# A change to a kernel

A Trainium2 kernel in Tile. Each change is traced through the code before it is run; then its result is given, and at the end why.

## The inputs

From the reference program:

~~~python
D_MODEL = 2048
BATCH = 1
SEQ = 256
DEPTH = 2
N_A_LAYERS = DEPTH // 2
N_B_LAYERS = DEPTH - N_A_LAYERS
NSA_HEADS = 16
NSA_KV_HEADS = 4
NSA_GROUP = NSA_HEADS // NSA_KV_HEADS
NSA_HEAD_DIM = D_MODEL // NSA_HEADS
CMP_BLOCK = 32
CMP_STRIDE = 16
CMP_HIDDEN = 4 * NSA_HEAD_DIM
SEL_BLOCK = 64
SEL_TOPK = 16
WINDOW = 512
FORCE_SCORE = 1.0e4
NSA_IN_COLS = NSA_HEADS * NSA_HEAD_DIM + 6 * NSA_KV_HEADS * NSA_HEAD_DIM + 3 * NSA_HEADS
DIFF_HEADS = 16
DIFF_KV_HEADS = 4
DIFF_GROUP = DIFF_HEADS // DIFF_KV_HEADS
DIFF_HEAD_DIM = D_MODEL // (2 * DIFF_HEADS)
DIFF_KV_COLS = DIFF_KV_HEADS * 2 * DIFF_HEAD_DIM * 2
D_FF = 4 * D_MODEL
ROPE_THETA = 500000.0
ROPE_FRACTION = 4
Q_BLOCK = 128
NORM_EPS = 1e-6
kernel_name = "yoco_nsa_diffattn_hybrid"
_drawn_inputs = setup_inputs
def setup_inputs(seed: int = 0) -> dict:
    key = jax.random.key(seed)
    ks = jax.random.split(key, 20)
    f32 = jnp.float32
    nrm = lambda k, shape, s: jax.random.normal(k, shape, f32) * s
    dk, d = NSA_HEAD_DIM, DIFF_HEAD_DIM
    return {
        "x": nrm(ks[0], (BATCH, SEQ, D_MODEL), 1.0),
        "attn_norm_g": 1.0 + nrm(ks[1], (DEPTH, D_MODEL), 0.02),
        "mlp_norm_g": 1.0 + nrm(ks[2], (DEPTH, D_MODEL), 0.02),
        "final_norm_g": 1.0 + nrm(ks[3], (D_MODEL,), 0.02),
        "nsa_w_in": nrm(ks[4], (N_A_LAYERS, D_MODEL, NSA_IN_COLS), D_MODEL ** -0.5),
        "nsa_cmp_pos": nrm(ks[5], (N_A_LAYERS, 2, CMP_BLOCK, dk), 0.1),
        "nsa_cmp_w1": nrm(ks[6], (N_A_LAYERS, 2, CMP_BLOCK * dk, CMP_HIDDEN), (CMP_BLOCK * dk) ** -0.5),
        "nsa_cmp_w2": nrm(ks[7], (N_A_LAYERS, 2, CMP_HIDDEN, dk), CMP_HIDDEN ** -0.5),
        "nsa_w_out": nrm(ks[8], (N_A_LAYERS, D_MODEL, D_MODEL), D_MODEL ** -0.5),
        "kv_norm_g": 1.0 + nrm(ks[9], (D_MODEL,), 0.02),
        "kv_w_shared": nrm(ks[10], (D_MODEL, DIFF_KV_COLS), D_MODEL ** -0.5),
        "diff_w_q": nrm(ks[11], (N_B_LAYERS, D_MODEL, 2 * DIFF_HEADS * d), D_MODEL ** -0.5),
        "diff_lambda": nrm(ks[12], (N_B_LAYERS, 4, d), 0.1),
        "diff_subln_g": 1.0 + nrm(ks[13], (N_B_LAYERS, 2 * d), 0.02),
        "diff_w_out": nrm(ks[14], (N_B_LAYERS, DIFF_HEADS * 2 * d, D_MODEL), D_MODEL ** -0.5),
        "mlp_w_up": nrm(ks[15], (DEPTH, D_MODEL, D_FF), D_MODEL ** -0.5),
        "mlp_w_down": nrm(ks[16], (DEPTH, D_FF, D_MODEL), D_FF ** -0.5),
    }
def setup_inputs(seed=0):
    import zlib
    import numpy as np
    out = dict(_drawn_inputs(seed))
    spreads = {}
    factors = {'attn_norm_g': 6.256, 'final_norm_g': 2.935, 'kv_norm_g': 6.159, 'diff_subln_g': 7.152}
    for name, (base, spread) in spreads.items():
        noise = np.random.default_rng([zlib.crc32(name.encode()), seed]).standard_normal(out[name].shape)
        drawn = base * np.exp(spread * noise) if base else spread * noise
        out[name] = __import__('jax').numpy.asarray(drawn.astype(out[name].dtype))
    for name, factor in factors.items():
        out[name] = (out[name] * factor).astype(out[name].dtype)
    return out
~~~

## The kernel

This version passes the check below.

~~~python
import heapq
import math
from contextlib import ExitStack
import concourse.bass as bass
import concourse.tile as tile
from concourse import mybir
from concourse._compat import with_exitstack
F32 = mybir.dt.float32
F32R = mybir.dt.float32r
AF = mybir.ActivationFunctionType
ALU = mybir.AluOpType
AX = mybir.AxisListType
P = 128
S = 256
D = 2048
NH = 16
DFF = 8192
EPS = 1e-6
NEG = -3.0e38
FLOOR = -1.0e38
WAIT_A = (2.0, 12.5, 4.0, 1.5, 7.0)
WAIT_B = (1.0, 8.5, 5.0, 5.5, 9.0, 7.0)
LAMBDA_INIT = 0.8 - 0.6 * math.exp(-0.3 * 1)
@with_exitstack
def kernel_body(
    ctx: ExitStack,
    tc: tile.TileContext,
    x_in: bass.AP,
    attn_norm_g: bass.AP,
    mlp_norm_g: bass.AP,
    final_norm_g: bass.AP,
    nsa_w_in: bass.AP,
    nsa_cmp_pos: bass.AP,
    nsa_cmp_w1: bass.AP,
    nsa_cmp_w2: bass.AP,
    nsa_w_out: bass.AP,
    kv_norm_g: bass.AP,
    kv_w_shared: bass.AP,
    diff_w_q: bass.AP,
    diff_lambda: bass.AP,
    diff_subln_g: bass.AP,
    diff_w_out: bass.AP,
    mlp_w_up: bass.AP,
    mlp_w_down: bass.AP,
    consts: bass.AP,
    out: bass.AP,
):
    nc = tc.nc
    cp = ctx.enter_context(tc.tile_pool(name="cp", bufs=1))
    sm = ctx.enter_context(tc.tile_pool(name="sm", bufs=2))
    sb = ctx.enter_context(tc.tile_pool(name="sb", bufs=2))
    pp = ctx.enter_context(tc.tile_pool(name="pp", bufs=2, space=bass.MemoryType.PSUM))
    uid = [0]
    def name(s):
        uid[0] += 1
        return f"{s}_{uid[0]}"
    BUFS = dict(raw=4, wh=4, wl=4, big=4, kv=4, q=3, qth=2, qtl=2, sa=2, sbt=2,
                psh=1, psl=1, pwh=1, pwl=1,
                ss=2, rs=2, rb=1, nrs=1, mx=3, den=3, sq=2)
    SMALL = ("ss", "rs", "nrs", "mx", "den", "sq")
    def T(shape, tag, dt=F32):
        return (sm if tag in SMALL else sb).tile(shape, dt, tag=tag, name=name(tag), bufs=BUFS[tag])
    PB = dict(acc=4, tp=4)
    def PT(tag):
        return pp.tile([P, 512], F32, tag=tag, name=name(tag), bufs=PB[tag])
    clock = [0.0]
    tasks = []
    seq = [0]
    class Task:
        def __init__(self, gen):
            self.gen = gen
            self.done = False
    def put(task, delay):
        seq[0] += 1
        heapq.heappush(tasks, (clock[0] + delay, seq[0], task))
    def spawn(gen, delay=0.0):
        task = Task(gen)
        put(task, delay)
        return task
    def step():
        _, _, task = heapq.heappop(tasks)
        try:
            put(task, next(task.gen))
        except StopIteration:
            task.done = True
    def tick():
        if tasks and tasks[0][0] <= clock[0]:
            step()
    def drain(*todo):
        for task in todo:
            while not task.done:
                clock[0] = max(clock[0], tasks[0][0])
                step()
    class Slots:
        def __init__(self, n):
            self.n = n
        def take(self):
            while self.n == 0:
                yield 0.3
            self.n -= 1
        def give(self):
            self.n += 1
    s_q, s_s, s_p, s_o = Slots(2), Slots(2), Slots(1), Slots(1)
    def mm(o, l, r, start, stop, shared=False):
        nc.tensor.matmul(o, lhsT=l, rhs=r, start=start, stop=stop, skip_group_check=shared)
        clock[0] += max(o.shape[-1], 256) / 2400.0
    def transpose(o, i, idn):
        nc.tensor.transpose(o, i, idn)
        clock[0] += 0.11
    def mm3(o, lh, ll, rh, rl, start, stop):
        mm(o, lh, rh, start, False)
        mm(o, lh, rl, False, False)
        mm(o, ll, rh, False, stop)
    def split(h, l, src, scale=None):
        if scale is None:
            nc.scalar.activation(h, src, AF.Copy)
            nc.vector.tensor_tensor(l, src, h.bitcast(F32), ALU.subtract)
        else:
            nc.scalar.activation(h, src, AF.Copy, scale=scale)
            nc.vector.scalar_tensor_tensor(l, src, scale, h.bitcast(F32), ALU.mult, ALU.subtract)
    ctx.enter_context(tc.manual_schedule(engines={mybir.EngineType.PE, mybir.EngineType.SP}))
    cst = cp.tile([P, 640], F32, name="cst")
    ident = cst[:, 0:128]
    cmask = cst[:, 128:384]
    vmask = cst[:, 384:448]
    cm2 = cmask.rearrange("p (a q) -> p a q", a=2)
    cosA = cst[:, 448:512].rearrange("p (t r) -> p t r", t=2)
    sinA = cst[:, 512:576].rearrange("p (t r) -> p t r", t=2)
    cosB = cst[:, 576:608].rearrange("p (t r) -> p t r", t=2)
    sinB = cst[:, 608:640].rearrange("p (t r) -> p t r", t=2)
    grow_a = T([32, P], "psh")
    nc.scalar.dma_start(grow_a, attn_norm_g.rearrange("l (k p) -> (l k) p", p=P))
    nc.scalar.dma_start(ident, consts[:, 0:128])
    x = [cp.tile([P, 2, 512], F32, name=f"x{c}") for c in range(4)]
    xv = x_in[0].rearrange("(t p) c -> p t c", p=P)
    nc.gpsimd.dma_start(cst[:, 128:640], consts[:, 128:640])
    grow = T([P, P], "psl")
    nc.vector.memset(grow, 0.0)
    nc.gpsimd.dma_start(grow[0:32, :], mlp_norm_g.rearrange("l (k p) -> (l k) p", p=P))
    nc.gpsimd.dma_start(grow[32:48, :], kv_norm_g.rearrange("(k p) -> k p", p=P))
    nc.gpsimd.dma_start(grow[48:49, :], diff_subln_g)
    nc.gpsimd.dma_start(grow[64:128, :], nsa_cmp_pos[0].rearrange("j l d -> (j l) d"))
    gates = cp.tile([P, 2, 48], F32, name="gates")
    gcol = cp.tile([P, 32], F32, name="gcol")
    gcol2 = cp.tile([P, P], F32, name="gcol2")
    pcol = gcol2[:, 64:128]
    lnh = cp.tile([P, 2], F32, name="lnh")
    nc.gpsimd.memset(lnh, -0.5)
    warm = cp.tile([P, 2], F32, name="warm")
    nc.scalar.activation(warm, lnh, AF.Exp)
    def g_attn(layer, k):
        return gcol[:, layer * 16 + k:layer * 16 + k + 1]
    def g_mlp(layer, k):
        return gcol2[:, layer * 16 + k:layer * 16 + k + 1]
    def g_kv(k):
        return gcol2[:, 32 + k:33 + k]
    plan = []
    def add_units(w, rows, c0):
        for r in rows:
            plan.append(w[r * 512:(r + 1) * 512, c0:c0 + 512])
    win = nsa_w_in[0]
    for c in (4, 5):
        add_units(win, range(4), c * 512)
    order_c = [(6, 0, 0), (7, 0, 4), (8, 1, 0), (9, 1, 4)]
    for c, j, u0 in order_c:
        for u in range(4):
            add_units(win, [u], c * 512)
            add_units(nsa_cmp_w1[0, j], [u0 + u], 0)
    for c in range(4):
        add_units(win, range(4), c * 512)
    def out_order():
        return ([(0, 0), (1, 0), (0, 1), (1, 1), (2, 0), (2, 1), (3, 0), (3, 1)] + [(2, 2), (3, 2), (0, 2), (1, 2)]
                + [(c, 3) for c in range(4)])
    OUT_FIRST = {(c, 0) for c in range(4)} | {(c, 2) for c in range(4)} | {(2, 3), (3, 3)}
    OUT_LAST = {(c, 1) for c in range(4)} | {(2, 2), (3, 2)} | {(c, 3) for c in range(4)}
    for c, g in out_order():
        add_units(nsa_w_out[0], [g], c * 512)
    def down_order(last):
        if not last:
            return [(c, u) for c in range(4) for u in range(4)]
        return ([(c, u) for c in range(2) for u in range(4)] + [(c, u) for c in (2, 3) for u in range(3)]
                + [(2, 3), (3, 3)])
    def mlp_plan(layer):
        for G in range(4):
            for c in range(4):
                add_units(mlp_w_up[layer], range(4), G * 2048 + c * 512)
            for c, u in down_order(layer == 1 and G == 3):
                add_units(mlp_w_down[layer], [4 * G + u], c * 512)
    mlp_plan(0)
    for c in range(2):
        add_units(kv_w_shared, range(4), c * 512)
    for c in range(4):
        add_units(diff_w_q[0], range(4), c * 512)
    for c, g in out_order():
        add_units(diff_w_out[0], [g], c * 512)
    mlp_plan(1)
    raws = {}
    units = {}
    pos = dict(raw=0, split=0, use=0)
    def issue_raw():
        i = pos["raw"]
        if i >= len(plan):
            return
        pos["raw"] += 1
        hv = []
        for hf in range(2):
            r = T([P, 2, 512], "raw")
            nc.sync.dma_start(r, plan[i][hf * 256:(hf + 1) * 256].rearrange("(k p) c -> p k c", p=P))
            hv.append(r)
        raws[i] = hv
    def issue_split():
        i = pos["split"]
        if i >= len(plan):
            return
        pos["split"] += 1
        us = []
        for r in raws.pop(i):
            h = T([P, 2, 512], "wh", F32R)
            l = T([P, 2, 512], "wl", F32R)
            split(h, l, r)
            us.append((h, l))
        units[i] = us
    def advance():
        with tc.high_priority():
            while pos["raw"] < min(len(plan), pos["use"] + 4):
                issue_raw()
            while pos["split"] < min(len(plan), pos["use"] + 2):
                issue_split()
    def next_unit():
        advance()
        i = pos["use"]
        pos["use"] += 1
        return units.pop(i)
    def unit_mm(us, ps, lhs, start, stop, ts_=(0, 1)):
        for kk in range(4):
            wh, wl = us[kk // 2]
            h, l = lhs(kk)
            for t in ts_:
                ts = slice(t * P, (t + 1) * P)
                mm3(ps[t], h[:, ts], l[:, ts], wh[:, kk % 2, :], wl[:, kk % 2, :],
                    start and kk == 0, stop and kk == 3)
                tick()
    def new_stats():
        return T([P, 2, 4], "ss"), T([P, 2], "rs")
    def stat_tile(ss, c, t):
        junk = T([P, 512], "sa")
        nc.scalar.activation(junk, x[c][:, t, :], AF.Square, accum_out=ss[:, t, c:c + 1])
    def stat_chunk(ss, c):
        for t in range(2):
            stat_tile(ss, c, t)
    def finish_stats(ss, rs):
        nc.vector.tensor_reduce(rs, ss, AX.X, ALU.add)
        nc.vector.tensor_scalar(rs, rs, 1.0 / D, EPS, ALU.mult, ALU.add)
        nc.gpsimd.tensor_tensor(rs, rs, lnh[:, 0:rs.shape[1]], ALU.pow)
    def xt_chunk(c, sets):
        for pr in range(2):
            if pr:
                yield 0.8
            tp = PT("tp")
            for kk in range(2):
                k = pr * 2 + kk
                for t in range(2):
                    transpose(tp[:, kk * 256 + t * P:kk * 256 + (t + 1) * P],
                                        x[c][:, t, k * P:(k + 1) * P], ident)
            for gf, xt in sets:
                for kk in range(2):
                    k = c * 4 + pr * 2 + kk
                    split(xt[k // 8][:, k % 8, 0, :], xt[k // 8][:, k % 8, 1, :],
                          tp[:, kk * 256:(kk + 1) * 256], gf(k))
    def new_xt(early=False):
        if early:
            ts = [T([P, 4224], "big", F32R) for _ in range(2)]
            return [t[:, 120:4216].rearrange("p (k s q) -> p k s q", k=8, s=2) for t in ts]
        return [T([P, 8, 2, S], "big", F32R) for _ in range(2)]
    def rope(dst, src, n, rot, ct, stb):
        h = rot // 2
        sv = src.rearrange("p t (n d) -> p t n d", n=n)
        dv = dst.rearrange("p t (n d) -> p t n d", n=n)
        b = T([P, 2, n, rot], "rb")
        for t in range(2):
            nc.gpsimd.tensor_tensor(b[:, t, :, 0:h], sv[:, t, :, h:rot],
                                    stb[:, t, None, 0:h].to_broadcast([P, n, h]), ALU.mult)
            nc.gpsimd.tensor_tensor(b[:, t, :, h:rot], sv[:, t, :, 0:h],
                                    stb[:, t, None, h:rot].to_broadcast([P, n, h]), ALU.mult)
        rv = dv[:, :, :, 0:rot]
        nc.gpsimd.tensor_tensor(rv, sv[:, :, :, 0:rot], ct[:, :, None, :].to_broadcast([P, 2, n, rot]), ALU.mult)
        nc.gpsimd.tensor_tensor(rv, rv, b, ALU.add)
    def evac_tok(ps, rs):
        o = T([P, 2, 512], "q")
        for t in range(2):
            nc.scalar.activation(o[:, t, :], ps[t], AF.Copy, scale=rs[:, t:t + 1])
        return o
    def transpose_k(src, th, tl):
        for pr in range(2):
            if pr:
                yield 0.8
            tp = PT("tp")
            for hh in range(2):
                for t in range(2):
                    h = pr * 2 + hh
                    transpose(tp[:, hh * 256 + t * P:hh * 256 + (t + 1) * P],
                              src[:, t, h * P:(h + 1) * P], ident)
            hs = slice(2 * pr, 2 * pr + 2)
            split(th[:, hs], tl[:, hs], tp.rearrange("p (h t q) -> p h t q", h=2, t=2))
    def split_v(ps, rs, vh, vl):
        for t in range(2):
            split(vh[:, t, :], vl[:, t, :], ps[t], rs[:, t:t + 1])
    def new_kv(*shape):
        return T([P, *shape], "kv", F32R)
    with tc.high_priority():
        for c in range(4):
            if c == 0:
                for t in range(2):
                    nc.sync.dma_start(x[c][:, t, :], xv[:, t, c * 512:(c + 1) * 512])
            else:
                nc.sync.dma_start(x[c], xv[:, :, c * 512:(c + 1) * 512])
            if c < 2:
                issue_raw()
    tp = PT("tp")
    transpose(tp[:, 0:32], grow_a, ident[0:32, 0:32])
    nc.vector.tensor_copy(gcol, tp[:, 0:32])
    gsub = cp.tile([P, 1], F32, name="gsub")
    def late_columns():
        tp = PT("tp")
        transpose(tp[:, 0:128], grow, ident)
        nc.vector.tensor_copy(gcol2, tp[:, 0:128])
        nc.vector.tensor_scalar(gsub, gcol2[:, 48:49], 1.0 - LAMBDA_INIT, None, ALU.mult)
        yield 0.0
    ss, rs = new_stats()
    xt = new_xt()
    xts = [spawn(xt_chunk(c, [(lambda k: g_attn(0, k), xt)]), 5.5 * c - 2.0) for c in range(4)]
    drain(xts[0])
    nrs = T([P, 2], "nrs")
    spawn(late_columns(), 10.0)
    gw = T([P, 16, 48], "q")
    def xlhs(h, l, base):
        return lambda kk: (h[:, base + kk, :], l[:, base + kk, :])
    def xtlhs(xt, base):
        return lambda kk: (xt[(base + kk) // 8][:, (base + kk) % 8, 0, :], xt[(base + kk) // 8][:, (base + kk) % 8, 1, :])
    def proj(xt, between=None, before=None):
        ps = [PT("acc"), PT("acc")]
        for u in range(4):
            if before is not None:
                drain(before[u])
                tick()
            unit_mm(next_unit(), ps, xtlhs(xt, 4 * u), u == 0, u == 3)
            if between is not None:
                between(u)
        return ps
    def make_X(tok, X, j):
        yield 2.0
        ya = [T([P, 16, 4, 15], "q") for _ in range(2)]
        for pr in range(2):
            if pr:
                yield 1.5
            tp = PT("tp")
            for hh in range(2):
                for t in range(2):
                    h = pr * 2 + hh
                    transpose(tp[:, hh * 256 + t * P:hh * 256 + (t + 1) * P],
                                        tok[:, t, h * P:(h + 1) * P], ident)
            tv = tp.rearrange("p (h q) -> p h q", h=2)
            for a in range(2):
                src = tv[:, :, 16 * a:16 * a + 240].rearrange("p h (n b) -> p b h n", b=16)
                pb = pcol[:, j * 32 + 16 * a:j * 32 + 16 * a + 16]
                nc.vector.tensor_tensor(ya[a][:, :, 2 * pr:2 * pr + 2, :], src,
                                        pb[:, :, None, None].to_broadcast([P, 16, 2, 15]), ALU.add)
        for a in range(2):
            split(X[:, 16 * a:16 * a + 16, 0:60], X[:, 16 * a:16 * a + 16, 60:120],
                  ya[a].rearrange("p b h n -> p b (h n)"))
    def load_gw():
        nc.sync.dma_start(gw, win[:, 5120:5168].rearrange("(k p) c -> p k c", p=P))
        yield 0.0
    spawn(load_gw(), 8.0)
    X, tX = [], []
    for j in range(2):
        ps = proj(xt, before=None if j else xts)
        if j == 0:
            for c in range(4):
                stat_chunk(ss, c)
            finish_stats(ss, rs)
            nc.vector.tensor_scalar(nrs, rs, -1.0, None, ALU.mult)
        tok = evac_tok(ps, rs)
        X.append(T([P, 32, 120], "big", F32R))
        tX.append(spawn(make_X(tok, X[j], j)))
    gwp = [T([P, 8, 96], tag, F32R) for tag in ("wh", "wl")]
    for i in range(2):
        split(gwp[i][:, :, 0:48], gwp[i][:, :, 48:96], gw[:, 8 * i:8 * i + 8, :])
    def make_gates():
        ps = PT("tp")
        for k in range(16):
            w = gwp[k // 8][:, k % 8, :]
            mm(ps[0:96, 0:256], w, xt[k // 8][:, k % 8, 0, :], k == 0, False)
            mm(ps[0:96, 0:256], w, xt[k // 8][:, k % 8, 1, :], False, k == 15)
        z = T([96, 256], "psh")
        nc.scalar.activation(z, ps[0:96, 0:256], AF.Copy)
        yield 1.0
        tp = PT("tp")
        for t in range(2):
            transpose(tp[:, t * 96:(t + 1) * 96], z[:, t * P:(t + 1) * P], ident[0:96, 0:96])
        tv = tp[:, 0:192].rearrange("p (t c) -> p t c", t=2)
        nc.scalar.activation(gates, tv[:, :, 48:96], AF.Copy)
        nc.vector.tensor_tensor(gates, gates, tv[:, :, 0:48], ALU.add)
        for t in range(2):
            nc.scalar.activation(gates[:, t, :], gates[:, t, :], AF.Exp, scale=nrs[:, t:t + 1])
        nc.vector.tensor_scalar(gates, gates, 1.0, None, ALU.add)
        nc.vector.reciprocal(gates, gates)
        gc = gates.rearrange("p t (h b) -> p t h b", b=3)[:, :, :, 0]
        nc.vector.tensor_scalar(gc, gc, 4.0, None, ALU.mult)
    tG = spawn(make_gates())
    drain(tG)
    w2t = T([P, 2, 4, P], "q")
    w2 = [w2t[:, j] for j in range(2)]
    for j in range(2):
        nc.gpsimd.dma_start(w2[j], nsa_cmp_w2[0, j].rearrange("(k p) d -> p k d", p=P))
    kch = cp.tile([P, P], F32R, name="kch")
    kcl = cp.tile([P, P], F32R, name="kcl")
    vcs = cp.tile([P, 4, P], F32R, name="vcs")
    def cmp_units(j, cps, first):
        def f(u):
            drain(tX[j])
            us = next_unit()
            for kk in range(4):
                l = first * 4 + u * 4 + kk
                wh, wl = us[kk // 2]
                mm(cps[0:120, :], X[j][:, l, :], wh[:, kk % 2, :], l == 0, False)
                mm(cps[0:120, :], X[j][:, l, :], wl[:, kk % 2, :], False, l == 31)
                tick()
        return f
    def compress_tail(cps, j):
        hs = T([120, 512], "sa")
        nc.scalar.activation(hs, cps[0:120, :], AF.Copy)
        yield 1.5
        tp = PT("tp")
        for k in range(4):
            transpose(tp[:, k * 120:(k + 1) * 120], hs[:, k * P:(k + 1) * P],
                                ident[0:120, 0:120])
        tv = tp[:, 0:480].rearrange("p (k c) -> p k c", k=4)
        u = T([P, 4, 60], "pwh")
        v = T([P, 4, 60], "pwl")
        nc.scalar.activation(v, tv[:, :, 60:120], AF.Copy)
        nc.vector.tensor_tensor(u, tv[:, :, 0:60], v, ALU.add)
        nc.gpsimd.tensor_tensor(v, u, u, ALU.mult)
        nc.vector.tensor_scalar(v, v, 0.044715, 1.0, ALU.mult, ALU.add)
        nc.gpsimd.tensor_tensor(v, v, u, ALU.mult)
        nc.scalar.activation(v, v, AF.Tanh, scale=math.sqrt(2.0 / math.pi))
        nc.vector.tensor_scalar(v, v, 1.0, None, ALU.add)
        gel = T([P, 4, 4, 32], "psh")
        nc.vector.memset(gel, 0.0)
        nc.gpsimd.tensor_tensor(gel.rearrange("p k h n -> p (k h) n")[:, :, 0:15],
                                u.rearrange("p k (h n) -> p (k h) n", n=15),
                                v.rearrange("p k (h n) -> p (k h) n", n=15), ALU.mult)
        gvs = []
        if j == 1:
            for h, tag in enumerate(("sa", "sa", "psl", "pwh")):
                gv = T([P, 4, 4, 32], tag)
                nc.gpsimd.tensor_copy(gv, gel[:, :, h, None, :].to_broadcast([P, 4, 4, 32]))
                gvs.append(gv)
        yield 10.0 if j == 0 else 16.0
        if j == 0:
            tp = PT("tp")
            for k in range(4):
                mm(tp[:, 0:128], w2[0][:, k, :], gel[:, k].rearrange("p h n -> p (h n)"), k == 0, k == 3)
            split(kch, kcl, tp[:, 0:128], half)
        else:
            tp = PT("tp")
            for h in range(4):
                gv = gvs[h]
                for k in range(4):
                    mm(tp[:, h * P:(h + 1) * P], gv[:, k].rearrange("p r n -> p (r n)"),
                       w2[1][:, k, :], k == 0, k == 3)
            vf = vcs.rearrange("p h d -> p (h d)")
            nc.scalar.activation(vf, tp, AF.Copy, scale=half)
            for r in (slice(32, 64), slice(96, 128)):
                nc.vector.scalar_tensor_tensor(vf[r], tp[r], half[r], vf[r].bitcast(F32), ALU.mult, ALU.subtract)
    half = cp.tile([P, 1], F32, name="half")
    nc.gpsimd.memset(half, 0.5)
    def project_k(ps, th, tl):
        t_ = evac_tok(ps, rs)
        rope(t_, t_, 4, 32, cosA, sinA)
        yield 6.0
        yield from transpose_k(t_, th, tl)
    ready = []
    kkh, kkl = new_kv(4, 4, P), new_kv(4, 4, P)
    vvh, vvl = new_kv(2, 2, 512), new_kv(2, 2, 512)
    for j in range(2):
        cps = PT("acc")
        ps = proj(xt, cmp_units(j, cps, 0))
        ready.append(spawn(project_k(ps, kkh[:, :, j::2, :], kkl[:, :, j::2, :])))
        tick()
        ps = proj(xt, cmp_units(j, cps, 4))
        split_v(ps, rs, vvh[:, j], vvl[:, j])
        ready.append(spawn(compress_tail(cps, j)))
        tick()
    oth, otl = T([P, 16, 256], "big", F32R), T([P, 16, 256], "big", F32R)
    scA = 128 ** -0.5
    def nsa_head(hd, qr, qo):
        g, i = hd // 4, hd % 4
        yield from s_q.take()
        tp = PT("tp")
        for s_, src in ((0, qr), (2, qo)):
            for t in range(2):
                transpose(tp[:, (s_ + t) * P:(s_ + t + 1) * P], src[:, t, i * P:(i + 1) * P], ident)
        qh = T([P, 4, P], "qth", F32R)
        ql = T([P, 4, P], "qtl", F32R)
        split(qh.rearrange("p a q -> p (a q)"), ql.rearrange("p a q -> p (a q)"), tp)
        yield WAIT_A[0]
        yield from s_s.take()
        A = PT("tp")
        mm3(A, qh[:, 3, :], ql[:, 3, :], kkh[:, g], kkl[:, g], True, True)
        B = PT("tp")
        mm3(B[:, 0:256], qh[:, 2, :], ql[:, 2, :], kkh[:, g, 0:2], kkl[:, g, 0:2], True, True)
        n = slice(g * 32, (g + 1) * 32)
        mm3(B[:, 256:288], qh[:, 0, :], ql[:, 0, :], kch[:, n], kcl[:, n], True, True)
        mm3(B[:, 288:320], qh[:, 1, :], ql[:, 1, :], kch[:, n], kcl[:, n], True, True)
        s_q.give()
        sA = T([P, 512], "sa")
        sB = T([P, 576], "sbt")
        sc = sB[:, 256:512].rearrange("p (t r n) -> p t r n", t=2, r=4)
        mx = T([P, 6], "mx")
        den = T([P, 6], "den")
        sv = sA.rearrange("p (a q) -> p a q", a=4)
        Av = A.rearrange("p (a q) -> p a q", a=4)
        spec = [
            (1, sB[:, 0:128], B[:, 0:128], cmask[:, 128:256], 1),
            (2, sB[:, 128:256], B[:, 128:256], cmask[:, 128:256], 2),
            (0, sB[:, 512:544], B[:, 256:288], vmask[:, 0:32], 0),
            (3, sB[:, 544:576], B[:, 288:320], vmask[:, 32:64], 0),
            (4, sv[:, 0::2, :], Av[:, 0::2, :], cm2, 1),
            (5, sv[:, 1::2, :], Av[:, 1::2, :], cm2, 2),
        ]
        for ix, so, si, mk, _ in spec:
            nc.vector.tensor_tensor_reduce(so, si, mk, 1.0, FLOOR, ALU.add, ALU.max, mx[:, ix:ix + 1])
        nc.vector.tensor_scalar(mx, mx, -scA, None, ALU.mult)
        es = []
        for ix, so, si, mk, br in spec:
            if br == 0:
                so, eo = so[:, None, :].to_broadcast([P, 4, 32]), sc[:, ix // 3]
            else:
                eo = so
            es.append((ix, eo))
            nc.scalar.activation(eo, so, AF.Exp, bias=mx[:, ix:ix + 1], scale=scA, accum_out=den[:, ix:ix + 1])
        nc.vector.tensor_scalar(den, den, 1e-30, None, ALU.max)
        nc.vector.reciprocal(den, den)
        dv = den.rearrange("p (t b) -> p t b", t=2)
        nc.vector.tensor_tensor(dv, dv, gates[:, :, hd * 3:hd * 3 + 3], ALU.mult)
        for ix, eo in es:
            nc.vector.tensor_scalar(eo, eo, den[:, ix:ix + 1], None, ALU.mult)
        yield WAIT_A[1]
        yield from s_p.take()
        pts = []
        for br, srcs in enumerate((
            (sB[:, 0:128], sA[:, 0:128], sB[:, 256:384], sB[:, 384:512]),
            (sB[:, 128:256], sA[:, 128:256], sA[:, 384:512], sA[:, 256:384]),
        )):
            tp = PT("tp")
            for s_, src in enumerate(srcs):
                transpose(tp[:, s_ * P:(s_ + 1) * P], src, ident)
            ph = T([P, 512], ("psh", "pwh")[br], F32R)
            pl = T([P, 512], ("psl", "pwl")[br], F32R)
            if br == 0:
                nc.scalar.activation(ph, tp, AF.Copy)
                nc.vector.tensor_tensor(pl[:, 0:256], tp[:, 0:256], ph[:, 0:256].bitcast(F32), ALU.subtract)
                lo = ph[64:128, 256:512]
                nc.vector.tensor_tensor(lo, tp[64:128, 256:512], lo.bitcast(F32), ALU.subtract)
            else:
                split(ph, pl, tp)
            pts.append((ph, pl))
        s_s.give()
        yield WAIT_A[2]
        o = PT("tp")
        ds = slice(g * P, (g + 1) * P)
        (ph, pl), (wph, wpl) = pts
        mm3(o[:, 0:256], vvh[:, 0, 0, ds], vvl[:, 0, 0, ds], ph[:, 0:256], pl[:, 0:256], True, False)
        mm(o[:, 0:256], vcs[:, g, :], ph[:, 256:512], False, False)
        mm3(o[:, 0:256], vvh[:, 1, 0, ds], vvl[:, 1, 0, ds], wph[:, 0:256], wpl[:, 0:256], False, False)
        mm3(o[:, 128:256], vvh[:, 1, 1, ds], vvl[:, 1, 1, ds], wph[:, 256:384], wpl[:, 256:384], False, False)
        mm3(o[:, 128:256], vvh[:, 0, 1, ds], vvl[:, 0, 1, ds], wph[:, 384:512], wpl[:, 384:512], False, True)
        s_p.give()
        split(oth[:, hd, :], otl[:, hd, :], o[:, 0:256])
    line = []
    def heads(fn, g, space, *args):
        while len(line) < 4 * g:
            yield 0.5
        for i in range(4):
            line.append(spawn(fn(g * 4 + i, *args)))
            yield space
    for g in range(4):
        ps = proj(xt)
        qr = evac_tok(ps, rs)
        qo = T([P, 2, 512], "q")
        for t in range(2):
            nc.scalar.activation(qo[:, t].rearrange("p (n d) -> p n d", d=128)[:, :, 32:128],
                                 ps[t].rearrange("p (n d) -> p n d", d=128)[:, :, 32:128],
                                 AF.Copy, scale=rs[:, t:t + 1])
        rope(qo, qr, 4, 32, cosA, sinA)
        if g == 0:
            drain(*ready)
        spawn(heads(nsa_head, g, WAIT_A[3], qr, qo), WAIT_A[4])
    def out_proj(oth, otl, sets, ss):
        done = []
        pss = {}
        for c, g in out_order():
            while len(line) < 4 * g + 4:
                clock[0] = max(clock[0], tasks[0][0])
                step()
            drain(*line[4 * g:4 * g + 4])
            if (c, g) in OUT_FIRST:
                pss[c] = [PT("acc"), PT("acc")]
            ps = pss[c]
            unit_mm(next_unit(), ps, xlhs(oth, otl, 4 * g), (c, g) in OUT_FIRST, (c, g) in OUT_LAST)
            if (c, g) in OUT_LAST:
                for t in range(2):
                    nc.vector.tensor_tensor(x[c][:, t, :], x[c][:, t, :], ps[t], ALU.add)
            if g == 3:
                done.append(spawn(xt_chunk(c, sets()), 3.5))
                stat_chunk(ss, c)
        line.clear()
        return done
    def up_unit(us, ps, xt, k0):
        for pair in range(2):
            for kk in range(4):
                wh, wl = us[kk // 2]
                k = k0 + kk
                both = xt[k // 8][:, k % 8].rearrange("p s q -> p (s q)")
                for b in (2 * pair, 2 * pair + 1):
                    bs = slice(b * P, (b + 1) * P)
                    mm(ps[b], wh[:, kk % 2, bs], both, k == 0, False)
                    mm(ps[b][:, 0:S], wl[:, kk % 2, bs], both[:, 0:S], False, k == 15)
                tick()
    def mlp(layer, xt, rs, last_hook, before):
        r2 = T([P, 2], "nrs")
        nc.vector.tensor_tensor(r2, rs, rs, ALU.mult)
        for G in range(4):
            hid = []
            for c in range(4):
                ps = [PT("acc" if c % 2 == 0 else "tp") for _ in range(4)]
                for u in range(4):
                    if G == 0 and c == 0:
                        drain(before[u])
                        tick()
                    up_unit(next_unit(), ps, xt, 4 * u)
                r = T([P, 4, S], "q")
                h = new_kv(2, 4, S)
                for b in range(4):
                    nc.scalar.activation(r[:, b, :], ps[b][:, S:2 * S], AF.Copy)
                    nc.vector.tensor_tensor(r[:, b, :], r[:, b, :], ps[b][:, 0:S], ALU.add)
                    nc.vector.scalar_tensor_tensor(r[:, b, :], r[:, b, :], 0.0, r[:, b, :], ALU.max, ALU.mult)
                    split(h[:, 0, b, :], h[:, 1, b, :], r[:, b, :])
                hid.append(h)
            def residual(c, t):
                nc.vector.scalar_tensor_tensor(x[c][:, t, :], pss[c][t], r2[:, t:t + 1], x[c][:, t, :],
                                               ALU.mult, ALU.add)
            pss = {}
            final = layer == 1 and G == 3
            kept = {}
            for c, u in down_order(final):
                if u == 0:
                    tag = "tp" if c >= 2 and G < 3 else "acc"
                    pss[c] = [PT(tag), PT(tag)]
                lhs = xlhs(hid[u][:, 0], hid[u][:, 1], 0)
                if final and c >= 2 and u == 3:
                    kept[c] = (next_unit(), lhs)
                    continue
                unit_mm(next_unit(), pss[c], lhs, u == 0, u == 3)
                if u == 3:
                    for t in range(2):
                        residual(c, t)
                    if G == 3:
                        last_hook(c)
            if final:
                for t in range(2):
                    for c in (2, 3):
                        unit_mm(kept[c][0], pss[c], kept[c][1], False, True, (t,))
                        residual(c, t)
                        stat_tile(ssf, c, t)
                    finish_tile(t)
    ss, rs2 = new_stats()
    box = {}
    def sets_mlp(layer):
        def f():
            if "xt" not in box:
                box["xt"] = new_xt(True)
            return [(lambda k: g_mlp(layer, k), box["xt"])]
        return f
    done = out_proj(oth, otl, sets_mlp(0), ss)
    finish_stats(ss, rs2)
    mxt = box.pop("xt")
    ssd, rsd = new_stats()
    def hook0(c):
        if "kv" not in box:
            box["kv"] = new_xt()
            box["dq"] = new_xt()
        xts.append(spawn(xt_chunk(c, [(g_kv, box["kv"]), (lambda k: g_attn(1, k), box["dq"])]), 3.5))
        stat_chunk(ssd, c)
    xts = []
    mlp(0, mxt, rs2, hook0, done)
    finish_stats(ssd, rsd)
    lamt = T([P, 256], "sbt")
    nc.gpsimd.dma_start(lamt, diff_lambda.rearrange("b f d -> b (f d)").to_broadcast([P, 256]))
    lv = lamt.rearrange("p (a b d) -> p a b d", a=2, b=2)
    lp = T([P, 2, 64], "pwl")
    nc.vector.tensor_tensor(lp, lv[:, :, 0, :], lv[:, :, 1, :], ALU.mult)
    lam2 = cp.tile([P, 2], F32, name="lam2")
    nlam = cp.tile([P, 1], F32, name="nlam")
    nc.vector.tensor_reduce(lam2, lp, AX.X, ALU.add)
    nc.scalar.activation(lam2, lam2, AF.Exp)
    nc.vector.tensor_tensor(nlam, lam2[:, 1:2], lam2[:, 0:1], ALU.subtract)
    nc.vector.tensor_scalar(nlam, nlam, -LAMBDA_INIT, None, ALU.add)
    kxt, dxt = box.pop("kv"), box.pop("dq")
    ps = proj(kxt, before=xts)
    t_ = evac_tok(ps, rsd)
    rope(t_, t_, 8, 16, cosB, sinB)
    dkh, dkl, dv = new_kv(4, 4, P), new_kv(4, 4, P), new_kv(2, 4, 2, P)
    for d in (dkh, dkl):
        for cc in range(2):
            r = slice(64 - cc * 64, 128 - cc * 64)
            nc.gpsimd.memset(d[r, :, cc::2, :].bitcast(F32), 0.0)
    def diff_keys():
        for pr in range(2):
            if pr:
                yield 0.8
            tp = PT("tp")
            for hh in range(2):
                for t in range(2):
                    h = pr * 2 + hh
                    transpose(tp[:, hh * 256 + t * P:hh * 256 + (t + 1) * P],
                              t_[:, t, h * P:(h + 1) * P], ident)
            hs = slice(2 * pr, 2 * pr + 2)
            tv = tp.rearrange("p (h t q) -> p h t q", h=2, t=2)
            for cc in range(2):
                r = slice(cc * 64, cc * 64 + 64)
                split(dkh[r, hs, cc::2, :], dkl[r, hs, cc::2, :], tv[r])
    ready = [spawn(diff_keys(), 6.0)]
    ps = proj(kxt)
    for t in range(2):
        split(dv[:, t, :, 0, :], dv[:, t, :, 1, :], ps[t].rearrange("p (g d) -> p g d", g=4), rsd[:, t:t + 1])
    oth, otl = T([P, 16, 256], "big", F32R), T([P, 16, 256], "big", F32R)
    scB = 64 ** -0.5
    def diff_head(hd, qr):
        g, i = hd // 4, hd % 4
        yield from s_q.take()
        tp = PT("tp")
        for t in range(2):
            transpose(tp[:, t * P:(t + 1) * P], qr[:, t, i * P:(i + 1) * P], ident)
        qh = T([P, 2, P], "qth", F32R)
        ql = T([P, 2, P], "qtl", F32R)
        split(qh.rearrange("p a q -> p (a q)"), ql.rearrange("p a q -> p (a q)"), tp[:, 0:256])
        yield WAIT_B[0]
        yield from s_s.take()
        A, B = PT("tp"), PT("tp")
        mm3(A, qh[:, 1, :], ql[:, 1, :], dkh[:, g], dkl[:, g], True, True)
        mm3(B[:, 0:256], qh[:, 0, :], ql[:, 0, :], dkh[:, g, 0:2], dkl[:, g, 0:2], True, True)
        s_q.give()
        sA, sB = T([P, 4, P], "sa"), T([P, 2, P], "sbt")
        Av, Bv = A.rearrange("p (a q) -> p a q", a=4), B[:, 0:256].rearrange("p (a q) -> p a q", a=2)
        mx = T([P, 4], "mx")
        den = T([P, 4], "den")
        spec = [
            (2, sA[:, 0::2], Av[:, 0::2], cm2),
            (3, sA[:, 1::2], Av[:, 1::2], cm2),
            (0, sB[:, 0], Bv[:, 0], cm2[:, 1]),
            (1, sB[:, 1], Bv[:, 1], cm2[:, 1]),
        ]
        for ix, so, si, mk in spec:
            nc.vector.tensor_tensor_reduce(so, si, mk, 1.0, FLOOR, ALU.add, ALU.max, mx[:, ix:ix + 1])
        nc.vector.tensor_scalar(mx, mx, -scB, None, ALU.mult)
        for ix, so, si, mk in spec:
            nc.scalar.activation(so, so, AF.Exp, bias=mx[:, ix:ix + 1], scale=scB, accum_out=den[:, ix:ix + 1])
        nc.vector.tensor_scalar(den, den, 1e-30, None, ALU.max)
        nc.vector.reciprocal(den, den)
        dn = den.rearrange("p (t c) -> p t c", c=2)
        nc.vector.tensor_scalar(dn[:, :, 1], dn[:, :, 1], nlam, None, ALU.mult)
        for e0, e1, t in ((sA[:, 0::2], sA[:, 1::2], 1), (sB[:, 0], sB[:, 1], 0)):
            nc.vector.tensor_scalar(e1, e1, den[:, t * 2 + 1:t * 2 + 2], None, ALU.mult)
            nc.vector.scalar_tensor_tensor(e0, e0, den[:, t * 2:t * 2 + 1], e1, ALU.mult, ALU.add)
        yield WAIT_B[1]
        yield from s_p.take()
        tp = PT("tp")
        for s_, src in enumerate((sB[:, 0], sA[:, 0], sA[:, 2])):
            transpose(tp[:, s_ * P:(s_ + 1) * P], src, ident)
        ph = T([P, 384], "psh", F32R)
        pl = T([P, 384], "psl", F32R)
        split(ph, pl, tp[:, 0:384])
        s_s.give()
        yield WAIT_B[2]
        yield from s_o.take()
        o = PT("tp")
        for t, blocks in ((0, ((0, 0),)), (1, ((1, 0), (2, 1)))):
            for n, (s_, kt) in enumerate(blocks):
                a = slice(s_ * P, (s_ + 1) * P)
                mm(o[:, t * 256:t * 256 + 256], ph[:, a], dv[:, kt, g].rearrange("p s d -> p (s d)"), n == 0, False)
                mm(o[:, t * 256:t * 256 + P], pl[:, a], dv[:, kt, g, 0, :], False, n == len(blocks) - 1)
        s_p.give()
        ov_ = o.rearrange("p (t s d) -> p t s d", t=2, s=2)
        sq = T([P, 2], "sq")
        junk = T([P, 2, P], "pwh")
        ob = T([P, 2, P], "pwl")
        nc.scalar.activation(ob, ov_[:, :, 1, :], AF.Copy)
        nc.vector.tensor_tensor(ob, ob, ov_[:, :, 0, :], ALU.add)
        for t in range(2):
            nc.scalar.activation(junk[:, t, :], ob[:, t, :], AF.Square, accum_out=sq[:, t:t + 1])
        nc.vector.tensor_scalar(sq, sq, 1.0 / 128, EPS, ALU.mult, ALU.add)
        nc.gpsimd.tensor_tensor(sq, sq, lnh, ALU.pow)
        for t in range(2):
            nc.vector.tensor_scalar(ob[:, t, :], ob[:, t, :], sq[:, t:t + 1], None, ALU.mult)
        yield WAIT_B[3]
        tp = PT("tp")
        for t in range(2):
            transpose(tp[:, t * P:(t + 1) * P], ob[:, t, :], ident)
        s_o.give()
        split(oth[:, hd, :], otl[:, hd, :], tp[:, 0:256], gsub)
    for g in range(4):
        ps = proj(dxt)
        qr = evac_tok(ps, rsd)
        rope(qr, qr, 8, 16, cosB, sinB)
        if g == 0:
            drain(*ready)
        spawn(heads(diff_head, g, WAIT_B[4], qr), WAIT_B[5])
    ss, rs3 = new_stats()
    done = out_proj(oth, otl, sets_mlp(1), ss)
    finish_stats(ss, rs3)
    mxt = box.pop("xt")
    ssf, rsf = new_stats()
    fg = T([P, D], "big")
    nc.gpsimd.dma_start(fg, final_norm_g.rearrange("(o c) -> o c", o=1).to_broadcast([P, D]))
    xg = T([P, 2, D], "big")
    ov = out[0].rearrange("(t p) c -> t p c", p=P)
    def hookf(c):
        cs = slice(c * 512, (c + 1) * 512)
        stat_chunk(ssf, c)
        for t in range(2):
            nc.gpsimd.tensor_tensor(xg[:, t, cs], x[c][:, t, :], fg[:, cs], ALU.mult)
    def finish_tile(t):
        r = rsf[:, t:t + 1]
        finish_stats(ssf[:, t:t + 1, :], r)
        for c in range(2):
            cs = slice(c * 512, (c + 1) * 512)
            nc.scalar.activation(xg[:, t, cs], xg[:, t, cs], AF.Copy, scale=r)
        nc.sync.dma_start(ov[t, :, 0:1024], xg[:, t, 0:1024])
        for c in (2, 3):
            cs = slice(c * 512, (c + 1) * 512)
            nc.vector.scalar_tensor_tensor(xg[:, t, cs], x[c][:, t, :], r, fg[:, cs], ALU.mult, ALU.mult)
        nc.sync.dma_start(ov[t, :, 1024:2048], xg[:, t, 1024:2048])
    mlp(1, mxt, rs3, hookf, done)
_INS = ['x', 'attn_norm_g', 'mlp_norm_g', 'final_norm_g', 'nsa_w_in', 'nsa_cmp_pos', 'nsa_cmp_w1',
        'nsa_cmp_w2', 'nsa_w_out', 'kv_norm_g', 'kv_w_shared', 'diff_w_q', 'diff_lambda',
        'diff_subln_g', 'diff_w_out', 'mlp_w_up', 'mlp_w_down']
_OUTS = [((1, 256, 2048), 'float32')]
def _consts():
    import numpy as np
    c = np.zeros((128, 640), np.float32)
    p = np.arange(128)
    c[:, 0:128] = np.eye(128, dtype=np.float32)
    c[:, 256:384] = np.where(p[None, :] <= p[:, None], 0.0, NEG)
    n = np.arange(32)
    for t in range(2):
        ok = (n[None, :] < 15) & (16 * n[None, :] + 31 <= (t * 128 + p)[:, None])
        c[:, 384 + 32 * t:416 + 32 * t] = np.where(ok, 0.0, NEG)
    def tables(head_dim, o):
        rot = head_dim // 4
        h = rot // 2
        e = (np.arange(0, rot, 2, dtype=np.float32) / np.float32(rot)).astype(np.float32)
        inv = (np.float32(1.0) / np.power(np.float32(500000.0), e)).astype(np.float32)
        ang = np.arange(S, dtype=np.float32)[:, None] * inv[None, :]
        cos, sin = np.cos(ang).astype(np.float32), np.sin(ang).astype(np.float32)
        for t in range(2):
            r = slice(t * 128, (t + 1) * 128)
            c[:, o + t * rot:o + t * rot + h] = cos[r]
            c[:, o + t * rot + h:o + (t + 1) * rot] = cos[r]
            b = o + 2 * rot + t * rot
            c[:, b:b + h] = -sin[r]
            c[:, b + h:b + rot] = sin[r]
    tables(128, 448)
    tables(64, 576)
    return c
def kernel(**inputs):
    import numpy as _np
    import concourse.bacc as _bacc
    import concourse.tile as _tile
    from concourse import mybir as _mybir
    from concourse.bass_utils import run_bass_kernel_spmd as _run
    nc = _bacc.Bacc("TRN2", target_bir_lowering=False, num_devices=1)
    arrays, args = {}, []
    given = {name: _np.ascontiguousarray(inputs[name]) for name in _INS}
    given["consts"] = _consts()
    for name, a in given.items():
        arrays[f"in_{name}_dram"] = a
        args.append(nc.dram_tensor(f"in_{name}_dram", a.shape, _mybir.dt.from_np(a.dtype), kind="ExternalInput").ap())
    for i, (shape, dtype) in enumerate(_OUTS):
        dt = _mybir.dt.from_np(_np.dtype(dtype))
        args.append(nc.dram_tensor(f"out_{i}_dram", shape, dt, kind="ExternalOutput").ap())
    with _tile.TileContext(nc) as tc:
        kernel_body(tc, *args)
    r = _run(nc, [arrays], core_ids=[0])
    got = tuple(r.results[0][f"out_{i}_dram"] for i in range(len(_OUTS)))
    return got[0]
~~~

## The check

Each version is built for the chip and then run in the instruction-level simulator with its race detector on. The run must end, and the outputs must be finite and agree with the reference within bounds. A version can fail by a data race, a semaphore race, a deadlock, NaN or inf, wrong values, a read of memory that it has not written, or a refusal by the build. The simulator fills memory that was never written with NaN and refuses most reads of bytes that still belong to an earlier tile. Tile gives a tile its slot at its first write; tiles of one tag take their slots in the order in which the code first writes them, while other ready work may be reordered; a deadlock over slots is found when the kernel is built.

## Change 1, to the kernel above

~~~diff
--- before.py
+++ after.py
@@ -18,7 +18,7 @@
 EPS = 1e-6
 NEG = -3.0e38
 FLOOR = -1.0e38
-WAIT_A = (2.0, 12.5, 4.0, 1.5, 7.0)
+WAIT_A = (4.0, 11.0, 4.5, 8.4, 7.0)
 WAIT_B = (1.0, 8.5, 5.0, 5.5, 9.0, 7.0)
 LAMBDA_INIT = 0.8 - 0.6 * math.exp(-0.3 * 1)
 @with_exitstack
@@ -129,11 +129,10 @@
     cosB = cst[:, 576:608].rearrange("p (t r) -> p t r", t=2)
     sinB = cst[:, 608:640].rearrange("p (t r) -> p t r", t=2)
     grow_a = T([32, P], "psh")
+    nc.scalar.dma_start(ident, consts[:, 0:128])
     nc.scalar.dma_start(grow_a, attn_norm_g.rearrange("l (k p) -> (l k) p", p=P))
-    nc.scalar.dma_start(ident, consts[:, 0:128])
     x = [cp.tile([P, 2, 512], F32, name=f"x{c}") for c in range(4)]
     xv = x_in[0].rearrange("(t p) c -> p t c", p=P)
-    nc.gpsimd.dma_start(cst[:, 128:640], consts[:, 128:640])
     grow = T([P, P], "psl")
     nc.vector.memset(grow, 0.0)
     nc.gpsimd.dma_start(grow[0:32, :], mlp_norm_g.rearrange("l (k p) -> (l k) p", p=P))
@@ -205,7 +204,14 @@
         hv = []
         for hf in range(2):
             r = T([P, 2, 512], "raw")
-            nc.sync.dma_start(r, plan[i][hf * 256:(hf + 1) * 256].rearrange("(k p) c -> p k c", p=P))
+            src = plan[i][hf * 256:(hf + 1) * 256].rearrange("(k p) c -> p k c", p=P)
+            if i == 0:
+                for k in range(2):
+                    nc.sync.dma_start(r[:, k, :], src[:, k, :])
+                    if hf == k == 0:
+                        nc.sync.dma_start(x[0][:, :, 256:512], xv[:, :, 256:512])
+            else:
+                nc.sync.dma_start(r, src)
             hv.append(r)
         raws[i] = hv
     def issue_split():
@@ -217,7 +223,11 @@
         for r in raws.pop(i):
             h = T([P, 2, 512], "wh", F32R)
             l = T([P, 2, 512], "wl", F32R)
-            split(h, l, r)
+            if i == 0:
+                for k in range(2):
+                    split(h[:, k, :], l[:, k, :], r[:, k, :])
+            else:
+                split(h, l, r)
             us.append((h, l))
         units[i] = us
     def advance():
@@ -307,11 +317,15 @@
             split(vh[:, t, :], vl[:, t, :], ps[t], rs[:, t:t + 1])
     def new_kv(*shape):
         return T([P, *shape], "kv", F32R)
+    idle = T([P, 512], "q", F32R)
+    nc.vector.memset(idle.bitcast(F32), 0.0)
+    tp = PT("tp")
+    for i in range(8):
+        nc.tensor.matmul(tp, lhsT=idle[:, 0:128], rhs=idle, start=i == 0, stop=i == 7)
     with tc.high_priority():
         for c in range(4):
             if c == 0:
-                for t in range(2):
-                    nc.sync.dma_start(x[c][:, t, :], xv[:, t, c * 512:(c + 1) * 512])
+                nc.sync.dma_start(x[0][:, :, 0:256], xv[:, :, 0:256])
             else:
                 nc.sync.dma_start(x[c], xv[:, :, c * 512:(c + 1) * 512])
             if c < 2:
@@ -329,7 +343,9 @@
     ss, rs = new_stats()
     xt = new_xt()
     xts = [spawn(xt_chunk(c, [(lambda k: g_attn(0, k), xt)]), 5.5 * c - 2.0) for c in range(4)]
-    drain(xts[0])
+    with tc.high_priority():
+        drain(xts[0])
+    nc.gpsimd.tensor_copy(ss.rearrange("p t c -> p (t c)"), xt[0][:, 3, 1, 0:8].bitcast(F32))
     nrs = T([P, 2], "nrs")
     spawn(late_columns(), 10.0)
     gw = T([P, 16, 48], "q")
@@ -368,10 +384,14 @@
         for a in range(2):
             split(X[:, 16 * a:16 * a + 16, 0:60], X[:, 16 * a:16 * a + 16, 60:120],
                   ya[a].rearrange("p b h n -> p b (h n)"))
+    def load_tables():
+        nc.sync.dma_start(cst[:, 128:640], consts[:, 128:640])
+        yield 0.0
     def load_gw():
         nc.sync.dma_start(gw, win[:, 5120:5168].rearrange("(k p) c -> p k c", p=P))
         yield 0.0
     spawn(load_gw(), 8.0)
+    spawn(load_tables(), 30.0)
     X, tX = [], []
     for j in range(2):
         ps = proj(xt, before=None if j else xts)
~~~

### Trace

1. The hunks, in order.
 - `WAIT_A` becomes (4.0, 11.0, 4.5, 8.4, 7.0). It sets the trace interleaving of `nsa_head` with the projections (tags q, qth, qtl, sa, sbt, tp, psh..pwl).
 - The `ident` and `grow_a` DMAs swap places on the ACT queue.
 - The Pool DMA of `cst[:, 128:640]` goes away.
 - `issue_raw` for i == 0 loads each raw half in two pieces, with a piece of x[0] between them.
 - `issue_split` for i == 0 splits per k.
 - `idle` (tag q) gets a memset and feeds 8 matmuls into a tp bank.
 - x[0] columns 0:256 load first.
 - `drain(xts[0])` is high priority, and a Pool copy writes `ss` from `xt[0]`.
 - `load_tables` loads `cst[:, 128:640]` on SP as a task with delay 30.

2. The swap of `ident` and `grow_a`: both are read first by `transpose(tp[:, 0:32], grow_a, ident[0:32, 0:32])`, traced after both writes. Tile orders that transpose behind both.

3. Is all of x[0] written before it is read? The c == 0 trip writes columns 0:256 for both t. Then `issue_raw()` runs with i = 0, since c < 2.
 - hf=0, k=0: `hf == k == 0` is true, so columns 256:512 load.
 - hf=0, k=1: 1 == 0 is false. hf=1, k=0: 1 == 0 is false. hf=1, k=1: k == 0 is false.

 Exactly one load covers 256:512. Each raw tile gets r[:, 0, :] and r[:, 1, :], all of [P,2,512]. `x` and `xv` are defined above the first call. `xt_chunk(0)` is spawned later, so its reads follow the writes in the trace.

4. Unit 0 splitting: k = 0 and 1 write h[:, k, :] and l[:, k, :], each from r[:, k, :]. The union is the full tile, and the use of wh/wl slots is the same two pairs. Values are unchanged, as the split is elementwise.

5. `idle`: `T([P, 512], "q", F32R)` takes 2 KiB inside a tag already sized by [P,2,512] tiles, so there is no growth. `nc.vector.memset(idle.bitcast(F32), 0.0)` writes all 512 columns before the matmuls read 0:128 and 0:512. The output is [128, 512] fp32, exactly one 2 KiB bank, with start at i=0 and stop at i=7. The operands are both F32R. Zeros give finite output.

6. Can the unread tp tile hold its bank, or be hit by another engine? Its only accessors are the 8 matmuls, so it is released after them. A later tile in that bank is written first by PE. The Trainium skill (TensorE page) states that MATMULs start and complete in program order, and Tile orders any evacuation behind its own producer. No cross-engine overlap arises.

7. Can `idle` starve tag q (3 slots)? The order of first writes is idle, gw or tok0, then `ya` pairs. idle needs only DVE and the first 8 PE instructions, so its slot comes back before `gw`. After that the count is gw, tok0, ya0, ya1: four tiles over three slots. ya1 waits for tok0, whose pr=1 transposes need only another tp bank and not ya1. That sequence proceeds, so idle adds no pressure at that moment.

8. The Pool copy: `ss` is [P,2,4], flattened to 8 columns. The source `xt[0][:, 3, 1, 0:8]` is the low part of k = 3. `xt_chunk(0)` runs pr=0 (k 0,1) and pr=1 (k 2,3), and `drain(xts[0])` finishes it before the copy is traced. So the bytes are written. Pool reads SBUF, which is legal for it. Does the copied content reach the statistics? `stat_chunk(ss, c)` for c = 0..3 writes `accum_out=ss[:, t, c:c + 1]` for all 8 columns. Other `ss` tiles have no initial write and yield finite sums, so `accum_out` overwrites. Tile orders Pool write, ACT write, DVE reduce. No trace of the copied value remains.

9. High priority around the drain: the task's first time is -2.0 and its second is about clock + 0.8, both earlier than xts[1] at 3.5. Only chunk 0 is traced inside. PE and SP keep manual order. The ACT and DVE splits gain priority but still wait for `gcol`, which depends on nothing later.

10. Who now writes `cst[:, 128:640]` before its first read? That region holds the masks and rope tables. The first reader in the trace is `rope(t_, t_, 4, 32, cosA, sinA)` in the first step of `project_k` for j=0. Clock count from the spawn:
 - one `proj` is 4 units × 4 kk × 2 t × 3 matmuls = 96 matmuls at 512/2400 = 0.213, or 20.5;
 - the first loop runs two, about 41, before `gwp`.

 Delay 30 expires before the middle of the second `proj`, with more than 16 `tick()` calls left in it. Each tick takes the earliest due task. The competitors are xts[1..3] (drained within the first proj), load_gw (8), late_columns (10) and make_X, all with few steps. `drain(tG)` and a third `proj` with compression matmuls follow before `project_k` is even spawned. So the load is traced long before the first rope; the mask readers in `nsa_head` come later still. `late_columns` and `make_gates` read only `ident` from cst.

11. Can the SP queue block on the table load or block behind it? The DMA writes a cst region with no earlier readers; a wait taken for the ident readers would be on earlier PE work. Raw DMAs ahead of it wait on splits of units two back, and those on matmuls of units four back, all traced before the table load. No edge from them points past the table load.

12. `WAIT_A[3]` = 8.4 stretches a group's heads: the last starts 7 + 3 × 8.4 = 32.2 after the spawn. Does the next group's `qo` need a q slot that only untraced transposes free? A head costs PE about 1.3 for transposes, 1.6 for scores and 1.4 for output, near 4.3. At one head per 8.4, heads take about half the clock, so a 20.5 projection stretches to near 40. Head 3's transposes at 32.2 thus normally precede the next group's evacuation. If they slipped later, `qo(g+1)` would wait on PE transposes while acc still has two other banks (4 in all). PE would block only at proj g+3, by which time they are traced.

13. Other head slots are protected by generator counts rather than by times.
 - qth/qtl (2): `s_q` = 2, given after the score matmuls.
 - sa/sbt (2): `s_s` = 2, given after the probability transposes.
 - psh..pwl (1): `s_p` = 1, given after the output matmuls.
 - mx/den (3) stay within the two `s_s` holders.

 tp readers write only into those guarded tiles, or into `oth`. Compress tails are finished by `drain(*ready)` before the first heads.

14. `out_proj` steps the heap until `line` is long enough, and the group 3 `heads` task remains alive there, so `tasks[0]` exists. acc use depends on out_order, not on the waits. `stat_chunk` takes sa only after all heads are drained.

15. Weighing: every new write covers its reads and the arithmetic is unchanged. The riskiest new access is the late `cst[:, 128:640]` load, closed by `spawn(load_tables(), 30.0)` against at least 41 clock units of projection before `project_k`. The remaining doubt is slot order under the new `WAIT_A`, which the `Slots` counts appear to cover. A pass is forecast.

Verdict before the run: it passes the check (chance of passing: 86 in 100).

### Result

The version passed the check.

## Why change 1 passed

A near version deadlocked:

~~~text
DeadlockException: Deadlock detected!
Tile q_587_2986 (needed by I-2987, InstActivation from kernel.py::613) is waiting for a slot of tag 'q' of pool 'sb' (bufs=3); all of that tag's slots are held by q_494_2504, q_495_2507, q_586_2983.
Tile wh_626_3178 (needed by I-3180, InstActivation from kernel.py::116) is waiting for a slot of tag 'wh' of pool 'sb' (bufs=4); all of that tag's slots are held by wh_595_3004, wh_597_3008, wh_619_3126, wh_621_3130.
Tile acc_615_3120 (needed by I-3134, InstMatmult from kernel.py::105) is waiting for a slot of tag 'acc' of pool 'pp' (bufs=4); all of that tag's slots are held by acc_497_2517, acc_498_2518, acc_591_2998, acc_592_2999.
[cut]
~~~

From that version to this one:

~~~diff
--- before.py
+++ after.py
@@ -19,5 +19,5 @@
 NEG = -3.0e38
 FLOOR = -1.0e38
-WAIT_A = (4.0, 11.0, 4.5, 9.2, 8.0)
+WAIT_A = (4.0, 11.0, 4.5, 8.4, 7.0)
 WAIT_B = (1.0, 8.5, 5.0, 5.5, 9.0, 7.0)
 LAMBDA_INIT = 0.8 - 0.6 * math.exp(-0.3 * 1)
~~~

The tightest place is tag `q` (3 slots) at the end of the A-layer heads. `qo` of a group needs a slot that the previous group's `qr`/`qo` hold until its last head's transposes. PE order is manual, so those transposes must be traced before PE reaches a matmul that depends on that `qo`.

In the near version the name counters identify the chain. q_586 and q_587 are group 3's `qr` and `qo`, followed by the rope tile and `new_stats()`. acc_591/592 are therefore `out_proj`'s (0,0) pair and acc_615 belongs to (1,0). q_494/495 are group 2's, and acc_497/498 are group 3's projection banks, still waiting for q_587. Group 2's remaining transposes thus stood behind I-3134 on PE, likely its last head's.

The two versions differ only in `WAIT_A`. Nominal start of the last head after its spawn is 8.0 + 3 × 9.2 = 35.6 there, and 7.0 + 3 × 8.4 = 32.2 here. Tick latency adds to each, and `while len(line) < 4 * g` likely carries lag between groups. The exact slip is not run. The rule comes from the code (slot counts, PE order) and the message.

On a chip. No chip run of this version is shown, and a pass in the simulator leaves that open.

The trace in hindsight. Step 12 decided it: it found the right chain, `qo` behind the older head transposes and then acc. Its closing claim is false: "PE would block only at proj g+3, by which time they are traced". For g = 2 there is no such projection. The third acc pair is `out_proj`'s (1,0), after only one unit, 24 matmuls or about 5.1 clock units, and the near version stopped there with the transposes untraced. Step 14's "acc use depends on out_order, not on the waits" holds only for the order in which banks are asked for: when acc_497/498 come free depends on `qo`, and through it on `WAIT_A`, as the near version shows. Step 15 rests on "the `Slots` counts", which do not guard tag `q`; only timing does. The result settles the `WAIT_A` doubt and the late table load for the simulator.

To carry over. When a change retimes generator tasks under manual PE order, follow each tile outside the `Slots` counts (here `q`) to its last traced reader, and compare that with the next accumulator demand, including the shorter phase after the loop.
